# A change to a kernel

A Trainium2 kernel in Tile for eight cores. Each change is traced through the code before it is run; then its result is given, and at the end why.

## The inputs

From the reference program:

~~~python
D_MODEL = 1024
BATCH = 1
SEQ = 512
DEPTH = 2
GRID_W = 64
CTX_LEN = 256
EPS = 1e-6
D_BRANCH = D_MODEL // 2
N_BRANCH = 3
HEAD_DIM = 64
ATT_HEADS = D_BRANCH // HEAD_DIM
ATT_KV_HEADS = ATT_HEADS // 4
WINDOW = 128
ATT_BLOCK = 128
ROPE_BASE = 10000.0
HG_DK = 128
HG_HEADS = D_BRANCH // HG_DK
HG_DV = D_BRANCH // HG_HEADS
HG_CHUNK = 64
MLP_CHUNK = 128
MLP_GROUP_DIM = 128
MLP_GROUPS = D_BRANCH // MLP_GROUP_DIM
D_FF = -(-8 * D_MODEL // (3 * 256)) * 256
IN_SPLITS = (ATT_HEADS * HEAD_DIM, ATT_KV_HEADS * HEAD_DIM, ATT_KV_HEADS * HEAD_DIM,
             D_BRANCH, D_BRANCH, D_BRANCH, D_BRANCH, D_BRANCH,
             D_BRANCH, D_BRANCH, N_BRANCH * D_MODEL)
D_IN = sum(IN_SPLITS)
kernel_name = "hybrid_gated_parallel_dit_block"
_drawn_inputs = setup_float32
def setup_float32(seed: int = 0) -> dict:
    key = jax.random.key(0)
    ks = jax.random.split(key, 24)
    nrm = lambda k, shape, s: jax.random.normal(k, shape, jnp.float32) * s
    D = D_MODEL
    return {
        'x': nrm(ks[0], (BATCH, SEQ, D), 1.0),
        'c': nrm(ks[1], (BATCH, D), 1.0),
        'ctx': nrm(ks[2], (BATCH, CTX_LEN, D), 1.0),
        'c_ctx': nrm(ks[3], (D,), 1.0),
        'w_ada': nrm(ks[4], (DEPTH, D, 6 * D), 0.5 * D ** -0.5),
        'b_ada': nrm(ks[5], (DEPTH, 6 * D), 0.02),
        'norm1_g': 1.0 + nrm(ks[6], (DEPTH, D), 0.02),
        'norm2_g': 1.0 + nrm(ks[7], (DEPTH, D), 0.02),
        'w_in': nrm(ks[8], (DEPTH, D, D_IN), D ** -0.5),
        'attn_sink': nrm(ks[9], (DEPTH, ATT_HEADS), 1.0),
        'hg_lb_logits': nrm(ks[10], (DEPTH, 2, D_BRANCH), 1.0),
        'hg_norm_g': 1.0 + nrm(ks[11], (DEPTH, D_BRANCH), 0.02),
        'mlp_v_norm_g': 1.0 + nrm(ks[12], (DEPTH, D_BRANCH), 0.02),
        'mlp_v_norm_b': nrm(ks[13], (DEPTH, D_BRANCH), 0.02),
        'mlp_ws': nrm(ks[14], (DEPTH, MLP_GROUPS, MLP_CHUNK, MLP_CHUNK), MLP_CHUNK ** -0.5),
        'mlp_bs': 1.0 + nrm(ks[15], (DEPTH, MLP_GROUPS, MLP_CHUNK), 0.02),
        'w_branch': nrm(ks[16], (DEPTH, N_BRANCH, D_BRANCH, D), D_BRANCH ** -0.5),
        'w_out': nrm(ks[17], (DEPTH, D, D), D ** -0.5),
        'w_ffn_gate': nrm(ks[18], (DEPTH, D, D_FF), D ** -0.5),
        'w_ffn_up': nrm(ks[19], (DEPTH, D, D_FF), D ** -0.5),
        'w_ffn_down': nrm(ks[20], (DEPTH, D_FF, D), D_FF ** -0.5),
        'final_norm_g': 1.0 + nrm(ks[21], (D,), 0.02),
    }
def setup_float32(seed=0):
    import zlib
    import numpy as np
    out = dict(_drawn_inputs(seed))
    spreads = {}
    factors = {'ctx': 3.551,
     'norm1_g': 5.764,
     'norm2_g': 6.793,
     'attn_sink': 8.0,
     'hg_lb_logits': 8.0,
     'hg_norm_g': 8.0,
     'mlp_v_norm_g': 8.0,
     'mlp_v_norm_b': 8.0,
     'mlp_bs': 8.0,
     'final_norm_g': 2.743}
    for name, (base, spread) in spreads.items():
        noise = np.random.default_rng([zlib.crc32(name.encode()), seed]).standard_normal(out[name].shape)
        drawn = base * np.exp(spread * noise) if base else spread * noise
        out[name] = __import__('jax').numpy.asarray(drawn.astype(out[name].dtype))
    for name, factor in factors.items():
        out[name] = (out[name] * factor).astype(out[name].dtype)
    return out
def setup_inputs():
    return {k: jnp.asarray(v).astype(jnp.bfloat16) for k, v in setup_float32(0).items()}
~~~

## The kernel

This version passes the check below. Parts that the changes do not touch are left out, as marked.

~~~python
import numpy as np
import ml_dtypes
import concourse.bass as bass
from concourse import mybir
BF = mybir.dt.bfloat16
F32 = mybir.dt.float32
ALU = mybir.AluOpType
ACT = mybir.ActivationFunctionType
AX = mybir.AxisListType
G8 = [list(range(8))]
ALL = ("core_a", "core_b", "hbm")
EPS = 1e-6
# ... lines 13 to 26 left out
def _consts():
    i = np.arange(128)
    I, Pp = i[:, None], i[None, :]
# ... lines 30 to 49 left out
        lev.append(np.concatenate(blocks, axis=1))
        msk.append(np.concatenate(masks, axis=1))
# ... lines 52 to 66 left out
    ident = np.eye(128, dtype=np.float32)
# ... lines 68 to 70 left out
    misc = np.concatenate([sel, ident, mleft, mright], axis=1).astype(ml_dtypes.bfloat16)
# ... lines 72 to 83 left out
def kernel(tc, ins, outs):
# ... lines 85 to 97 left out
    with st:
        P1 = st.enter_context(tc.sbuf_pool(name="p1", bufs=1))
# ... lines 100 to 102 left out
        def bank(name, tag, dt=F32):
            return PS.tile([128, 512 if dt == F32 else 1024], dt, name=name, tag=tag, bufs=2)
        def bank2(name):
            return PS.tile([128, 2, 512], F32, name=name, tag="sp", bufs=1)
        def t1(shape, dt, name, **kw):
            return P1.tile(shape, dt, name=name, tag=name, **kw)
        def bc(ap, axis, shape):
            return ap.unsqueeze(axis).to_broadcast(shape)
# ... lines 111 to 114 left out
        mm = nc.tensor.matmul
        V = nc.vector
        A_ = nc.scalar
        def set_ln():
            A_.preload_act_table_set("natural_log_exp_and_others")
        def set_et():
            A_.preload_act_table_set("exp_and_others")
# ... lines 122 to 127 left out
        misc = t1([128, 640], BF, "misc")
        A_.dma_start(out=misc[:, 256:640], in_=misc_d[:, 256:640])
        A_.dma_start(out=vrow[0:8, :], in_=ins["c"][0].rearrange("(k p) -> k p", p=128))
        A_.dma_start(out=vrow[8:16, :], in_=ins["c_ctx"][:].rearrange("(k p) -> k p", p=128))
        A_.dma_start(out=vrow[16:18, :], in_=ins["b_ada"][0, bass.ds(pid * 256, 256)].rearrange("(k p) -> k p", p=128))
        A_.dma_start(out=vrow[18:34, :], in_=ins["norm1_g"][:].rearrange("l (k p) -> (l k) p", p=128))
        ident = misc[:, 256:384]
        mleft = misc[:, 384:512]
        mright = misc[:, 512:640]
        ADA = {"a": (0, 0, 2, "wbc", 16), "b": (0, 2048, 4, "SC", 66), "c": (1, 0, 6, "SA", 70)}
        wada = {}
        def load_ada(key, on=None):
            l, c0, nb, tg, _ = ADA[key]
# ... lines 141 to 145 left out
        brow = P1.tile([1, 772], BF, name="brow", tag="vn")
        wR = [None, None]
        wA = [None, None]
        wG = [None, None]
        def cols(l, dst, off, n, on=None):
            v = ins["w_in"][l].rearrange("(k p) n -> p k n", p=128)
            hold(nc.sync.dma_start(out=dst, in_=v[:, :, bass.ds(off, n)]), on)
        def load_winR(l, on=None):
# ... lines 154 to 159 left out
        def load_winV(l, on=None):
            cols(l, wR[l][:, :, 64:128], 3840 + pid * 64, 64, on)
            cols(l, wR[l][:, :, 0:64], 640 + d_kv * 64, 64, on)
        def load_winA(l, on=None):
# ... lines 164 to 172 left out
        def load_winG(l, on=None):
# ... lines 174 to 183 left out
        for (key, n) in (("mlp_bs", 128), ("mlp_v_norm_g", 64), ("mlp_v_norm_b", 64), ("hg_lb_logits", 128), ("attn_sink", 1)):
# ... lines 185 to 188 left out
        wsr = t1([128, 2, 128], BF, "wsr")
# ... lines 190 to 205 left out
            w = P1.tile([128, 8, 1024], BF, name=f"wo{l}", tag="SA")
# ... lines 207 to 225 left out
        ones1 = t1([1, 128], BF, "ones1")
# ... lines 227 to 234 left out
        SEG = [(0, 64, 0), (64, 96, 1)]
        xT = t1([128, 8, 96], F32, "xT")
        for h in range(2):
            pt = bank(f"xt{h}", "b1", BF)
# ... lines 239 to 242 left out
        def collect(groups, stream):
            sync = []
            for sends, acq in groups:
                sync += acq
            with tc.collective(replica_groups=G8, shared_outs=sync, sems=len(groups), stream=stream) as cc:
                tots = []
                for (sends, acq), rv in zip(groups, cc.sems):
                    tot = 0
                    for (o, i, mode) in sends:
                        if mode == "agk":
                            tot += cc.remote_dma_broadcast_einops(o, i, remote_sem=rv, repeat="R p k n -> S p k R n")
                        elif mode == "ag":
                            tot += cc.remote_dma_broadcast_einops(o, i, remote_sem=rv, repeat="R p f -> S p R f")
                        else:
                            tot += cc.remote_dma_broadcast_einops(o, i, remote_sem=rv, rearrange="R p S f -> S p R f")
                    tots.append(tot)
                for (sends, acq), rv, tot in zip(groups, cc.sems, tots):
                    cc.wait_inc(rv, tot, acquire=acq)
        adaS = [{}, {}]
        adav = {}
        def ada(key):
            l, c0, nb, _, bo_ = ADA[key]
            ps = bank(f"ada{key}", "pt")
            for i in range(nb):
                for k in range(8):
                    mm(ps[:, 2 * i:2 * i + 2], wada[key][:, k, i * 128:(i + 1) * 128], scT[:, k, :], start=(k == 0), stop=(k == 7))
            mine = P1.tile([128, 2 * nb], F32, name=f"adam{key}", tag=f"adam{key}")
            V.tensor_tensor(mine[:].rearrange("p (i w) -> p i w", w=2), ps[:, 0:2 * nb].rearrange("p (i w) -> p i w", w=2),
                            bc(vv(bo_, nb), 2, [128, nb, 2]), ALU.add)
            allv = P1.tile([128, 8, 2 * nb], F32, name=f"adaa{key}", tag=f"adaa{key}")
            collect([([(allv[:], mine[:], "ag")], [allv[:]])], "ada")
            adav[key] = allv[:].rearrange("p r (i w) -> p (r i) w", w=2).rearrange("p (v j) w -> p v j w", j=8)
        def ada_1(key):
            l = ADA[key][0]
            v = adav[key]
            A1 = P1.tile([128, 8, 2], F32, name=f"A1_{l}", tag=f"A1_{l}")
            V.scalar_tensor_tensor(A1[:], v[:, 1], 1.0, bc(n1g[l], 2, [128, 8, 2]), ALU.add, ALU.mult)
            adaS[l].update(A1=A1, B1=v[:, 0])
        def ada_2(key):
            l = ADA[key][0]
            v = adav[key]
            o = 0 if key == "b" else 2
            A2 = P1.tile([128, 8, 2], F32, name=f"A2_{l}", tag=f"A2_{l}")
            V.scalar_tensor_tensor(A2[:], v[:, o + 2], 1.0, bc(n2g[l], 2, [128, 8, 2]), ALU.add, ALU.mult)
            gg = P1.tile([128, 2, 8, 2], F32, name=f"gg_{l}", tag=f"gg_{l}")
            V.tensor_scalar(gg[:, 0], v[:, o], 0.5, None, ALU.mult)
            V.tensor_scalar(gg[:, 1], v[:, o + 3], 0.5, None, ALU.mult)
            adaS[l].update(A2=A2, B2=v[:, o + 1], g1=gg[:, 0], g2=gg[:, 1])
        def warm(n):
# ... lines 292 to 297 stand in the diff
            sq = P1.tile([128, 8, hi - lo], BF, name=f"sq{w}", tag=f"sq{w}")
            for h in range(2):
                A_.activation(sq[:, 4 * h:4 * h + 4], xT[:, 4 * h:4 * h + 4, lo:hi], ACT.Square)
            sqt[w] = sq
        def norm_rs(w):
            lo, hi, _ = SEG[w]
            n = hi - lo
            ps = bank("nps", "b1")
            for k in range(8):
                mm(ps[:, 0:n], onesD[:], sqt[w][:, k, :], start=(k == 0), stop=(k == 7))
            rs = P1.tile([128, n], F32, name=f"rs{w}", tag=f"rs{w}")
            rsqrt(rs[:], ps[:, 0:n])
            rst[w] = rs
        def norm_xa(w, A):
            lo, hi, _ = SEG[w]
            n = hi - lo
            xa = P1.tile([128, 8, n], F32, name=f"xa{w}", tag=f"xa{w}")
            V.tensor_tensor(xa[:], xT[:, :, lo:hi], bc(A[:, :, w], 2, [128, 8, n]), ALU.mult)
# ... lines 316 to 333 left out
        for w in range(2):
            lo, hi, _ = SEG[w]
# ... lines 336 to 338 left out
            V.tensor_tensor(hs[:], xT[:, :, lo:hi], bc(rst[w][:], 1, [128, 8, n]), ALU.mult)
            hraw.append(hs)
        vT = t1([128, 76], F32, "vT")
        pv = bank("pv", "pt", BF)
        nc.tensor.transpose(pv[:, 0:34], vrow[:], ident[0:34, 0:34])
# ... lines 344 to 349 left out
        cth = t1([128, 16], F32, "cth")
        A_.activation(cth[:], vv(0, 16), ACT.Exp, scale=-1.0)
        V.tensor_scalar(cth[:], cth[:], UMAX, 1.0, ALU.min, ALU.add)
        V.reciprocal(cth[:], cth[:])
# ... lines 354 to 360 stand in the diff
        hgh = t1([128, 2, 4], F32, "hgh")
        def late_vectors():
            pv = bank("pv", "pt", BF)
            nc.tensor.transpose(pv[:, 0:42], wrow[:], ident[0:42, 0:42])
            V.tensor_copy(vT[:, 34:76], pv[:, 0:42])
            V.tensor_scalar(hgh[:].rearrange("p l h -> p (l h)"), vv(50, 8), 0.5, None, ALU.mult)
        hT = [hx0, hc0]
        first = None
        def modulate(w, k, eng):
            h_ = hT[w]
            a_, b_ = adaS[0]["A1"][:, k, w:w + 1], adaS[0]["B1"][:, k, w:w + 1]
            if eng == "v":
                return V.tensor_scalar(h_[:, k, :], h_[:, k, :], a_, b_, ALU.mult, ALU.add)
            return A_.activation(h_[:, k, :], h_[:, k, :], ACT.Identity, scale=a_, bias=b_)
        for k in (0, 1, 2, 3, 4):
            first = modulate(0, k, "v")
        for k in (5, 6, 7):
            modulate(0, k, "a")
# ... lines 379 to 385 stand in the diff
                V.tensor_copy(bcs[:, o:o + n], pb[:, 0:n])
        bsb = [bcs[:, 0:128], bcs[:, 128:256]]
        vgb = [bcs[:, 256:320], bcs[:, 320:384]]
# ... lines 389 to 395 left out
        hold(nc.sync.dma_start(out=misc[:, 0:256], in_=misc_d[:, 0:256]), first)
# ... lines 397 to 412 left out
        def layer(l, hx, hc):
            need = l == 0
            S = adaS[l]
            W = 96 if need else 64
            LO = 0 if need else 2
            wr, wa = wR[l], wA[l]
            segs = SEG if need else SEG[:1]
            rv = P1.tile([128, 6, 256], BF, name="rv", tag="rv")
# ... lines 421 to 426 left out
            def lhs(tt, k):
                return hc[:, k, 128 * tt:128 * tt + 128] if tt < 2 else hx[:, k, 128 * (tt - 2):128 * (tt - 1)]
            def rowp(tt, tag):
                ps = bank("rowp", tag)
                for t in (tt, tt + 1):
                    o = (t - tt) * 256
                    for k in range(8):
                        i_ = mm(ps[:, o:o + 256], lhs(t, k), wr[:, k, 128:384], start=(k == 0), stop=(k == 7))
                        mark.setdefault("first", i_)
                        if tt < 2:
                            mark.setdefault("ctx", i_)
                pv_ = ps[:].rearrange("p (t n) -> p t n", t=2)
                A_.activation(u[:, tt:tt + 2, :], pv_[:, :, 128:256], ACT.Exp, scale=-1.0)
                V.tensor_copy(rv[:, tt:tt + 2, 128:256], pv_[:, :, 0:128])
            def rowv(a, b, tag):
                ps = bank("rowv", tag)
                for t in range(a, b):
# ... lines 444 to 451 stand in the diff
                if l == 1:
                    lu = P1.tile([128, 4, 128], F32, name="lu", tag="scr3", bufs=2)
# ... lines 454 to 471 stand in the diff
            rowp(2, "pa")
            if need:
                for k in (0, 1, 2, 3, 4):
                    modulate(1, k, "v")
                for k in (5, 6, 7):
                    modulate(1, k, "a")
# ... lines 478 to 498 stand in the diff
                load_br(1, mark["ctx"])
                load_wo(1, mark["ctx"])
                load_winG(1, mark["ctx"])
                load_brc(1, mark["ctx"])
            px = projx(wa, 0, "pa")
            xc = P1.tile([128, 512], BF, name="xc", tag="xc")
# ... lines 505 to 510 stand in the diff
                for tt in range(a, b):
                    nc.tensor.transpose(pk[:, (tt - a) * 128:(tt - a + 1) * 128], kr[:, tt, :], ident)
                A_.copy(kT[:, a * 128:b * 128], pk[:, 0:(b - a) * 128])
# ... lines 514 to 523 stand in the diff
            for tt in range(6):
                mm(pe_[:, 1, 256 + tt:257 + tt], nhi[:, tt, :], lev[:, 1152:1153], start=True, stop=True)
            ke = P1.tile([128, 6, 128], BF, name="ke", tag="ke")
            A_.activation(ke[:, 2:6, :], pe_[:, 0, :].rearrange("p (t n) -> p t n", t=4), ACT.Exp, scale=-1.0)
            A_.activation(ke[:, 0:2, :], pe_[:, 1, 0:256].rearrange("p (t n) -> p t n", t=2), ACT.Exp, scale=-1.0)
# ... lines 529 to 543 stand in the diff
            for dst, o, tg in ((aq, 0, "b1"), (ak, 128, "pa")):
                pr = bank("pr", tg)
                mm(pr[0:64, :], misc[:, o:o + 64], xc[:], start=True, stop=False)
                mm(pr[0:64, :], misc[:, o + 64:o + 128], xs[:], start=False, stop=True)
                A_.copy(dst[:], pr[0:64, :])
            pr = bank("pr", "pt")
            mm(pr[0:64, 0:256], misc[:, 128:192], qkc[:], start=True, stop=True)
            A_.copy(akc[:], pr[0:64, 0:256])
            ag_src = P1.tile([64, 8, 2, W], BF, name=f"ag_src{W}", tag="ag_src")
            c_src = P1.tile([128, 8, W], BF, name=f"c_src{W}", tag="c_src")
            o_src = P1.tile([128, 8, W], BF, name=f"o_src{W}", tag="o_src")
            g_src = P1.tile([128, 8, 3, W], BF, name=f"g_src{W}", tag="g_src")
            g_d = P1.tile([128, 8, 3, W], BF, name=f"g_d{W}", tag="g_d")
# ... lines 557 to 559 left out
            cuT = P1.tile([128, 768], BF, name="cuT", tag="cuT")
            tb = P1.tile([64, 768], F32, name="tb", tag="scr3", bufs=2)
            kvs = P1.tile([128, 6, 128], F32, name="kvs", tag="scr3", bufs=2)
            Sst = P1.tile([128, 6, 128], F32, name="Sst", tag="e1")
            Sin = P1.tile([128, 6, 128], BF, name="Sin", tag="Sin")
            GP = nc.gpsimd
            def states():
                for (a, b) in ((2, 6), (0, 2)):
# ... lines 568 to 574 stand in the diff
                    if i == 0:
                        V.memset(Sst[:, 0, :], 0.0)
                    if need or i >= 2:
                        GP.tensor_copy(Sin[:, bass.ds(ci, 1), :].rearrange("p a n -> p (a n)"), Sst[:, i, :])
                    if i < 5:
                        V.scalar_tensor_tensor(Sst[:, i + 1, :], Sst[:, i, :], Dt[:, bass.ds(ci, 1)],
                                               kvs[:, bass.ds(ci, 1), :].rearrange("p a n -> p (a n)"), ALU.mult, ALU.add)
            def f_bgcu(c):
                ps = projc(wa, 2, "b1") if c else projx(wa, 2, "b1")
# ... lines 584 to 591 stand in the diff
                A_.activation(g_src[:, :, b, lo:hi], ps[:, 0:n].rearrange("p (s w) -> p s w", s=8), ACT.Tanh, scale=0.5)
            def mlp_norm():
                sm = P1.tile([128, 6, 2], F32, name="sm", tag="sm")
                V.tensor_reduce(sm[:].rearrange("p t w -> p (t w)"), sta[:].rearrange("p r f -> p f r"), AX.X, ALU.add)
# ... lines 596 to 599 left out
                V.tensor_scalar(var[:], var[:], 0.0, EPS, ALU.max, ALU.add)
                nc.gpsimd.tensor_tensor(var[:], var[:], nhalf[:].to_broadcast([128, 6]), ALU.pow)
                mark["sm"], mark["var"] = sm, var
            def mlp_norm2():
                sm, var = mark["sm"], mark["var"]
                vn = P1.tile([128, 6, 64], F32, name="vn", tag="vn")
                V.tensor_tensor(vn[:], cvv, bc(sm[:, :, 0], 2, [128, 6, 64]), ALU.subtract)
                vb = P1.tile([128, 6, 64], BF, name="vb", tag="vb")
                V.tensor_tensor(vb[:], vn[:], bc(var[:], 2, [128, 6, 64]), ALU.mult)
                mark["vn"] = vb
            def mlp_norm3():
                vn = mark["vn"]
                V.tensor_tensor(vn[:], vn[:], bc(vgb[l], 1, [128, 6, 64]), ALU.mult)
                vnb = P1.tile([128, 6, 64], BF, name="vnb", tag="vnb")
                V.tensor_tensor(vnb[:], vn[:], bc(vbb[l], 1, [128, 6, 64]), ALU.add)
                mark["vnb"] = vnb
            def mlp_out():
                vnb = mark["vnb"]
                for (a, b, lo, hi) in ((2, 6, 0, 64), (0, 2, 64, 96)) if need else ((2, 6, 0, 64),):
# ... lines 619 to 635 stand in the diff
                qc = qT[:, tt * 128:(tt + 1) * 128]
                kc = kT[:, tt * 128:(tt + 1) * 128]
                for h in range(2):
                    pa = bank("parg", "pa")
                    mark["args"] = mm(pa[:], nhi[:, tt, :], lev[:, 512 * h:512 * h + 512], start=True, stop=True)
# ... lines 641 to 647 stand in the diff
                qc = qT[:, tt * 128:(tt + 1) * 128]
                kc = kT[:, tt * 128:(tt + 1) * 128]
                att = P2.tile([128, 8, 128], BF, name="att", tag="att")
                for h in range(2):
                    pt = bank("patt", "pt")
                    for a in range(4 * h, 4 * h + 4):
                        mm(pt[:, (a % 4) * 128:(a % 4 + 1) * 128], EK[:, a, :] if a < 7 else kc, EQ[:, a, :] if a < 7 else qc,
# ... lines 655 to 663 stand in the diff
                if tt < 2:
                    A_.activation(o_src[:, 4 * tt:4 * tt + 4, 64:96], po[:, 0:128].rearrange("p (s w) -> p s w", s=4), ACT.Copy, scale=QS)
                else:
                    A_.activation(o_src[:, 2 * (tt - 2):2 * (tt - 2) + 2, 0:64], po[:, 0:128].rearrange("p (s w) -> p s w", s=2), ACT.Copy, scale=QS)
            Pms, PTs = {}, {}
            def locs_of(qi):
                j = qi - 2
                return [t for t in (j - 1, j, j + 1) if 0 <= t < 4] if qi >= 2 else []
            def at_score(qi):
                j = qi - 2
                locs = locs_of(qi)
                qa = aq[:, j * 128:(j + 1) * 128] if qi >= 2 else qkc[0:64, qi * 128:(qi + 1) * 128]
                nk = len(locs) + 2
                sp = bank2("sp")
                sf = sp[:].rearrange("p a n -> p (a n)")
                if locs:
# ... lines 680 to 682 left out
                    mm(sf[:, 0:nl_], qa, ak[:, locs[0] * 128:locs[0] * 128 + nl_], start=True, stop=not (ml or mr), skip_group_check=True)
                    if ml:
                        mm(sf[:, 0:128], ident, mleft, start=False, stop=not mr, skip_group_check=True)
# ... lines 686 to 688 left out
                for u_ in range(2):
                    mm(sf[:, c0 + 128 * u_:c0 + 128 * u_ + 128], qa, akc[:, 128 * u_:128 * u_ + 128], start=True, stop=True)
                nkk = nk * 128
                mm(sf[:, nkk:nkk + 1], ones1[:], sink8[:, l:l + 1], start=True, stop=True)
                mx = P2.tile([128, 1], F32, name="mx", tag="mx")
                V.tensor_reduce(mx[:], sf[:, 0:nkk + 1], AX.X, ALU.max)
# ... lines 695 to 698 left out
                A_.activation(Pm[:, 0:nkk + 1], sf[:, 0:nkk + 1], ACT.Exp, bias=nb[:], scale=0.125, accum_out=den[:])
                Pms[qi] = (Pm, den, nkk)
            def at_norm(qi):
                Pm, den, nkk = Pms[qi]
                V.reciprocal(den[:], den[:])
                V.tensor_scalar(Pm[:, 0:nkk], Pm[:, 0:nkk], den[:], None, ALU.mult)
                Pms[qi] = Pm
            def at_tr(qi):
                nk = len(locs_of(qi)) + 2
                pp = bank("pp", "b1", BF)
                for a in range(nk):
                    nc.tensor.transpose(pp[:, a * 128:(a + 1) * 128], Pms[qi][:, a * 128:(a + 1) * 128], ident)
# ... lines 711 to 798 stand in the diff
            orr = P1.tile([128, 4, W], F32, name=f"orr{W}", tag="kT")
            bT = P1.tile([128, 4, W], BF, name=f"bT{W}", tag="xs")
            mT = P1.tile([128, 8, W], BF, name=f"mT{W}", tag="qT")
            odv = o_d[:].rearrange("p (h e) w -> p h e w", e=2)
            gdv = g_d[:].rearrange("p r b w -> p (r b) w").rearrange("p (b j) w -> p b j w", b=3)
            bgh = P1.tile([128, 4, W], F32, name=f"bgh{W}", tag="scr3", bufs=2)
            def ro_pre(w):
                lo, hi, _ = SEG[w]
                n = hi - lo
                V.tensor_tensor(bgh[:, :, lo:hi], ag_d[:].rearrange("p r b w -> p r b w")[:, 1:9:2, 1, lo:hi],
                                bc(hgh[:, l, :], 2, [128, 4, n]), ALU.mult)
            def ro_sum(w):
                lo, hi, _ = SEG[w]
                V.tensor_tensor(os_[:, :, lo:hi], odv[:, :, 0, lo:hi], odv[:, :, 1, lo:hi], ALU.add)
                V.tensor_tensor(osq[:, :, lo:hi], os_[:, :, lo:hi], os_[:, :, lo:hi], ALU.mult)
                V.tensor_tensor(os_[:, :, lo:hi], os_[:, :, lo:hi], bgh[:, :, lo:hi], ALU.mult)
            def ro_rs(w):
                lo, hi, _ = SEG[w]
                n = hi - lo
                ph = bank("ph", "b1")
                phv = ph[:, 0:4 * n].rearrange("p (h w) -> p h w", h=4)
                for h in range(4):
                    mm(phv[:, h], onesH[:], osq[:, h, lo:hi], start=True, stop=True)
                A_.activation(orr[:, :, lo:hi], phv, ACT.Ln, bias=epsT[:])
                A_.activation(orr[:, :, lo:hi], orr[:, :, lo:hi], ACT.Exp, scale=-0.5)
            def ro_b(w):
                lo, hi, _ = SEG[w]
                V.tensor_tensor(bT[:, :, lo:hi], os_[:, :, lo:hi], orr[:, :, lo:hi], ALU.mult)
            gms = {}
            def mg_ac(w, j0, jn, tag):
                lo, hi, _ = SEG[w]
# ... lines 830 to 840 left out
                def evac():
                    V.scalar_tensor_tensor(gm[:, 0, j0:j0 + jn], gdv[:, 0, j0:j0 + jn, lo:hi], 1.0, pyv[:, 0], ALU.add, ALU.mult)
                    V.scalar_tensor_tensor(gm[:, 1, j0:j0 + jn], gdv[:, 2, j0:j0 + jn, lo:hi], 1.0, pyv[:, 1], ALU.add, ALU.mult)
                    V.tensor_tensor(gm[:, 0, j0:j0 + jn], gm[:, 0, j0:j0 + jn], gm[:, 1, j0:j0 + jn], ALU.add)
                return evac
            def mg_b(w, tags):
                lo, hi, _ = SEG[w]
# ... lines 848 to 859 left out
            def resid(w, views, g):
                lo, hi, _ = SEG[w]
                n = hi - lo
                for (j0, jn, pv_) in views:
                    tmp = P1.tile([128, 8, n], F32, name=f"rt{w}", tag="scr3", bufs=2)
                    V.tensor_tensor(tmp[:, j0:j0 + jn], pv_, bc(g[:, j0:j0 + jn, w], 2, [128, jn, n]), ALU.mult)
                    V.tensor_tensor(xT[:, j0:j0 + jn, lo:hi], xT[:, j0:j0 + jn, lo:hi], tmp[:, j0:j0 + jn], ALU.add)
            def outp(w, nk, pick, g, tags, mid=None):
                lo, hi, _ = SEG[w]
                n = hi - lo
                jn = 8 // len(tags)
                for t_, tg in enumerate(tags):
                    p1_ = bank("pwo", tg)
                    v_ = p1_[:, 0:jn * n].rearrange("p (j w) -> p j w", j=jn)
                    for j in range(t_ * jn, t_ * jn + jn):
# ... lines 875 to 877 left out
                        if mid is not None and j == 1:
                            mid()
                    resid(w, [(t_ * jn, jn, v_)], g)
            def outp_parts(w, parts, pick, g, tags):
                n = SEG[w][1] - SEG[w][0]
                jn = 8 // len(tags)
                vs = [bank("pwo", tg)[:, 0:jn * n].rearrange("p (j w) -> p j w", j=jn) for tg in tags]
                for pi, (a, b) in enumerate(parts):
                    for t_ in range(len(tags)):
                        for j in range(t_ * jn, t_ * jn + jn):
                            for k in range(a, b):
                                lw, rh = pick(j, k)
                                mm(vs[t_][:, j - t_ * jn], lw, rh, start=(pi == 0 and j == t_ * jn and k == a),
# ... lines 891 to 893 left out
            def wout(w):
                lo, hi, _ = SEG[w]
                outp(w, 8, lambda j, k: (wo[l][:, k, j * 128:(j + 1) * 128], mT[:, k, lo:hi]), S["g1"], (("pt", "pt"), ("b1",))[w])
            ev0 = mg_ac(0, 0, 4, "pt")
            for w in range(len(segs)):
                ro_pre(w)
# ... lines 900 to 916 stand in the diff
            if need:
                mg_b(1, ("b1",))
            xa = norm_xa(0, S["A2"])
# ... lines 920 to 922 left out
            if need:
                wout(1)
                norm_sq(1)
# ... lines 926 to 932 stand in the diff
            for (lo, hi, w) in segs:
                n = hi - lo
                N = 8 * n
# ... lines 936 to 939 left out
                for i in range(3):
                    M = 128 if i < 2 else 96
                    pg = bank("pg", "pa")
                    pu = bank("pu", "pt")
                    for (pp_, gu) in ((pg, 0), (pu, 1)):
                        for k in range(8):
                            i_ = mm(pp_[0:M, 0:N], wg[l][:, k, gu, i * 128:i * 128 + M], hsrc[:, k, :], start=(k == 0), stop=(k == 7))
                            if ffirst is None and (gu == 1 or not need):
# ... lines 948 to 950 left out
                    th = P2.tile([128, 512], F32, name="th", tag="E")
                    A_.activation(th[0:M, 0:N], pg[0:M, 0:N], ACT.Tanh, scale=0.5)
                    V.scalar_tensor_tensor(th[0:M, 0:N], th[0:M, 0:N], 1.0, pg[0:M, 0:N], ALU.add, ALU.mult)
# ... lines 954 to 966 left out
            set_ln()
            def down(w, mid=None):
# ... lines 969 to 972 left out
                outp(w, 24, pick, S["g2"], (("b1", "b1"), ("pa", "pt"))[w], mid) if need else outp_parts(w, ((0, 16), (16, 24)), pick, S["g2"], ("b1", "b1"))
            down(0)
            if not need:
# ... lines 976 to 980 left out
            def mid():
                norm_rs(0)
                res.append(norm_send(0, xa, S1["B1"]))
            down(1, mid)
            hx = res[0]
            norm_sq(1)
# ... lines 987 to 992 stand in the diff
        norm_sq(0)
        xa = P1.tile([128, 8, 64], F32, name="xa0", tag="xa0")
        V.tensor_tensor(xa[:], xT[:, :, 0:64], bc(fng, 2, [128, 8, 64]), ALU.mult)
# ... lines 996 to 998 left out
        for h in range(2):
            V.tensor_tensor(fo[:, 4 * h:4 * h + 4], xa[:, 4 * h:4 * h + 4], bc(rst[0][:], 1, [128, 4, 64]), ALU.mult)
            pf = bank("pf", "b1", BF)
            for k in range(4):
                nc.tensor.transpose(pf[0:64, k * 128:(k + 1) * 128], fo[:, 4 * h + k, :], ident)
            fr = P1.tile([64, 512], BF, name=f"fr{h}", tag=("xc", "xs")[h])
            if h == 0:
                A_.copy(fr[:], pf[0:64, 0:512])
# ... lines 1007 to 1009 left out
            groups.append(([(fa[:], fr[:], "ag")], [fa[:]], fa))
        collect([g_[0:2] for g_ in groups], "main")
        for h in range(2):
            (nc.sync, nc.scalar)[h].dma_start(out=outs[0][0].rearrange("(r p) n -> p r n", r=8)[:, :, 512 * h:512 * h + 512], in_=groups[h][2][:])
~~~

## The check

Each version is built for the chip and then run in the instruction-level simulator with its race detector on. The run must end, and the outputs must be finite and agree with the reference within bounds. A version can fail by a data race, a semaphore race, a deadlock, NaN or inf, wrong values, a read of memory that it has not written, or a refusal by the build. The simulator fills memory that was never written with NaN and refuses most reads of bytes that still belong to an earlier tile. Tile gives a tile its slot at its first write; tiles of one tag take their slots in the order in which the code first writes them, while other ready work may be reordered; a deadlock over slots is found when the kernel is built.

## Change 1, to the kernel above

~~~diff
--- before.py
+++ after.py
@@ -292,6 +292,10 @@
             pz = bank("pz", "b1")
             for _ in range(n):
                 mm(pz[:], ident, lev[:, 0:512], start=True, stop=True)
+        def warm0(n):
+            pz = bank("pz", "b1")
+            for _ in range(n):
+                mm(pz[:, 0:384], ident, misc[:, 256:640], start=True, stop=True)
         sqt, rst = {}, {}
         def norm_sq(w):
             lo, hi, _ = SEG[w]
@@ -354,7 +358,9 @@
         scT = t1([128, 8, 2], BF, "scT")
         V.tensor_tensor(scT[:].rearrange("p k w -> p w k"), cth[:].rearrange("p (w k) -> p w k", w=2),
                         vv(0, 16).rearrange("p (w k) -> p w k", w=2), ALU.mult)
+        warm0(8)
         ada("a")
+        warm0(13)
         hx0 = gather(0, hraw[0])
         hc0 = gather(1, hraw[1])
         ada_1("a")
@@ -379,7 +385,6 @@
         bcs = t1([128, 768], BF, "bcs")
         sink8 = t1([1, 2], BF, "sink8")
         def row_consts():
-            V.tensor_scalar(sink8[:], brow[0:1, 768:770], 8.0, None, ALU.mult)
             for (o, n) in ((0, 512), (512, 256)):
                 pb = bank("pbc", "b1")
                 mm(pb[:, 0:n], ones1[:], brow[0:1, o:o + n], start=True, stop=True)
@@ -444,8 +449,8 @@
                     o = (t - a) * 128
                     for k in range(8):
                         mm(ps[:, o:o + 128], lhs(t, k), wr[:, k, 0:128], start=(k == 0), stop=(k == 7))
-                V.tensor_copy(rv[:, a:b, 0:128], ps[:, 0:(b - a) * 128].rearrange("p (t n) -> p t n", n=128))
-            def fgate(a, b):
+                return lambda: V.tensor_copy(rv[:, a:b, 0:128], ps[:, 0:(b - a) * 128].rearrange("p (t n) -> p t n", n=128))
+            def fgate(a, b, hook=None):
                 n = b - a
                 V.tensor_scalar(u[:, a:b], u[:, a:b], UMAX, None, ALU.min)
                 A_.activation(nl[:, a:b], u[:, a:b], ACT.Ln, bias=1.0)
@@ -454,18 +459,22 @@
                     V.tensor_tensor(lu[:, 0:n], u[:, a:b], bc(lbv[:], 1, [128, n, 128]), ALU.mult)
                 A_.activation(e1[:, a:b], nl[:, a:b], ACT.Exp, scale=-1.0)
                 if l == 1:
+                    if hook is not None:
+                        hook()
                     A_.activation(lu[:, 0:n], lu[:, 0:n], ACT.Ln, bias=1.0)
                     V.tensor_tensor(nl[:, a:b], nl[:, a:b], lu[:, 0:n], ALU.subtract)
                     V.tensor_tensor(e1[:, a:b], e1[:, a:b], bc(olb[:], 1, [128, n, 128]), ALU.mult)
                 V.tensor_copy(nhi[:, a:b], nl[:, a:b])
+                if hook is not None and l == 0:
+                    hook()
                 V.tensor_tensor(kr[:, a:b], u[:, a:b], e1[:, a:b], ALU.mult)
             def projx(w_, ct, tag):
-                px = bank("px", tag)
+                px = bank("px", tag) if isinstance(tag, str) else tag
                 for k in range(8):
                     mm(px[:], w_[:, k, ct * 128:(ct + 1) * 128], hx[:, k, :], start=(k == 0), stop=(k == 7))
                 return px
             def projc(w_, ct, tag):
-                pc = bank("pc", tag)
+                pc = bank("pc", tag) if isinstance(tag, str) else tag
                 for k in range(8):
                     mm(pc[:, 0:256], w_[:, k, ct * 128:(ct + 1) * 128], hc[:, k, :], start=(k == 0), stop=(k == 7))
                 return pc
@@ -478,21 +487,26 @@
             rowp(4, "pt")
             fgate(2, 6)
             rowp(0, "pa")
-            fgate(0, 2)
-            set_et()
             qT = P1.tile([128, 768], BF, name="qT", tag="qT")
             tq = P1.tile([128, 768], F32, name="tq", tag="scr3", bufs=2)
-            def qsilu(ps, a, b):
-                A_.activation(tq[:, a:b], ps[:, 0:b - a], ACT.Tanh, scale=0.5)
-                V.scalar_tensor_tensor(qT[:, a:b], tq[:, a:b], 1.0, ps[:, 0:b - a], ALU.add, ALU.mult)
-            qsilu(projx(wa, 1, "b1"), 256, 768)
-            rowv(2, 6, "pt")
-            if need:
-                qsilu(projc(wa, 1, "b1"), 0, 256)
-            rowv(0, 2, "pt")
-            if need:
-                row_consts()
-                late_vectors()
+            qp = bank2("qp")
+            projx(wa, 1, qp[:, 0, :])
+            ev_va = rowv(2, 6, "pt")
+            if need:
+                projc(wa, 1, qp[:, 1, :])
+            ev_vb = rowv(0, 2, "pt")
+            if need:
+                V.tensor_scalar(sink8[:], brow[0:1, 768:770], 8.0, None, ALU.mult)
+            fgate(0, 2, ev_va)
+            ev_vb()
+            set_et()
+            def qtanh(a, b, h):
+                A_.activation(tq[:, a:b], qp[:, h, 0:b - a], ACT.Tanh, scale=0.5)
+            def qmul(a, b, h):
+                V.scalar_tensor_tensor(qT[:, a:b], tq[:, a:b], 1.0, qp[:, h, 0:b - a], ALU.add, ALU.mult)
+            qtanh(256, 768, 0)
+            if need:
+                qtanh(0, 256, 1)
             if need:
                 load_winR(1, None)
             else:
@@ -505,6 +519,9 @@
             xs = P1.tile([128, 512], BF, name="xs", tag="xs")
             V.tensor_tensor(xc[:], px[:], cs[:, 0:512], ALU.mult)
             V.tensor_tensor(xs[:], px[:], cs[:, 512:1024], ALU.mult)
+            qmul(256, 768, 0)
+            if need:
+                qmul(0, 256, 1)
             kT = P1.tile([128, 768], BF, name="kT", tag="kT")
             for (a, b) in ((2, 6), (0, 2)) if need else ((2, 6),):
                 pk = bank("pk", "b1", BF)
@@ -514,10 +531,6 @@
             pc = projc(wa, 0, "pt")
             qkc = P1.tile([128, 256], BF, name="qkc", tag="qkc")
             A_.copy(qkc[:], pc[:, 0:256])
-            pw = bank("pw", "b1", BF)
-            nc.tensor.transpose(pw[:, 0:128], wsr[:, l, :], ident)
-            wsT = P1.tile([128, 128], BF, name="wsT", tag="wsT")
-            V.tensor_copy(wsT[:], pw[:, 0:128])
             pe_ = bank2("pend")
             mm(pe_[:, 0, :], lev[:, 1024:1152], nhi[:, 2:6, :], start=True, stop=True)
             mm(pe_[:, 1, 0:256], lev[:, 1024:1152], nhi[:, 0:2, :], start=True, stop=True)
@@ -529,15 +542,6 @@
             Dt = P1.tile([128, 6], F32, name="Dt", tag="Dt")
             A_.activation(Dt[:], pe_[:, 1, 256:262], ACT.Exp, scale=-1.0)
             V.tensor_tensor(ke[:], ke[:], kr[:], ALU.mult)
-            stt = P1.tile([128, 12], F32, name="stt", tag="stt")
-            sv = stt[:].rearrange("p (t w) -> p t w", w=2)
-            cvv = rv[:, :, 64:128]
-            V.tensor_reduce(sv[:, :, 0], cvv, AX.X, ALU.add)
-            sta = P1.tile([128, 8, 12], F32, name="sta", tag="sta")
-            sqf = P1.tile([128, 6, 64], F32, name="sqf", tag="scr3", bufs=2)
-            V.tensor_tensor(sqf[:], cvv, cvv, ALU.mult)
-            V.tensor_reduce(sv[:, :, 1], sqf[:], AX.X, ALU.add)
-            collect([([(sta[:], stt[:], "ag")], [sta[:]])], "stat")
             aq = P1.tile([64, 512], BF, name="aq", tag="aq")
             ak = P1.tile([64, 512], BF, name="ak", tag="ak")
             akc = P1.tile([64, 256], BF, name="akc", tag="akc")
@@ -568,7 +572,7 @@
                     kvp = bank("kvp", "pt")
                     for tt in range(a, b):
                         mm(kvp[:, (tt - a) * 128:(tt - a + 1) * 128], ke[:, tt, :], rv[:, tt, 128:256], start=True, stop=True)
-                    V.tensor_copy(kvs[:, a:b, :], kvp[:, 0:(b - a) * 128].rearrange("p (t n) -> p t n", n=128))
+                    A_.copy(kvs[:, a:b, :], kvp[:, 0:(b - a) * 128].rearrange("p (t n) -> p t n", n=128))
             def states_rec():
                 for i in range(6):
                     ci = vslot[i]
@@ -584,8 +588,8 @@
                 n, t0, lo, hi = (256, 0, 64, 96) if c else (512, 256, 0, 64)
                 A_.copy(cuT[64:128, t0:t0 + n], ps[64:128, 0:n])
                 A_.activation(tb[:, t0:t0 + n], ps[0:64, 0:n], ACT.Tanh, scale=0.5)
-                V.scalar_tensor_tensor(ag_src[:, :, 1, lo:hi], tb[:, t0:t0 + n].rearrange("p (s w) -> p s w", s=8), 1.0,
-                                       ps[0:64, 0:n].rearrange("p (s w) -> p s w", s=8), ALU.add, ALU.mult)
+                post.append(lambda: V.scalar_tensor_tensor(ag_src[:, :, 1, lo:hi], tb[:, t0:t0 + n].rearrange("p (s w) -> p s w", s=8), 1.0,
+                                                           ps[0:64, 0:n].rearrange("p (s w) -> p s w", s=8), ALU.add, ALU.mult))
             def f_gate(b, c):
                 ps = projc(wG[l], b, "b1") if c else projx(wG[l], b, "b1")
                 n, lo, hi = (256, 64, 96) if c else (512, 0, 64)
@@ -619,17 +623,14 @@
                     n = b - a
                     pm = bank("pm", "pt")
                     for tt in range(a, b):
-                        mm(pm[64:128, (tt - a) * 128:(tt - a + 1) * 128], vnb[:, tt, :], wsT[:], start=True, stop=True)
-                    def evac(a=a, b=b, lo=lo, hi=hi, n=n, pm=pm):
-                        mt = P1.tile([128, 4, 128], BF, name="mt", tag="mt")
-                        V.tensor_tensor(mt[64:128, 0:n, :], pm[64:128, 0:n * 128].rearrange("p (t n) -> p t n", n=128),
-                                        bc(bsb[l][64:128], 1, [64, n, 128]), ALU.add)
-                        V.tensor_tensor(c_src[64:128, :, lo:hi], mt[64:128, 0:n, :].rearrange("p t (s w) -> p (t s) w", w=hi - lo),
-                                        cuT[64:128, a * 128:b * 128].rearrange("p (s w) -> p s w", s=8), ALU.mult)
-                    post.append(evac)
+                        mm(pm[64:128, (tt - a) * 128:(tt - a + 1) * 128], vnb[:, tt, :], wsT[:], start=True, stop=False)
+                        mm(pm[64:128, (tt - a) * 128:(tt - a + 1) * 128], ones1[:, 0:64], bsb[l][0:1], start=False, stop=True)
+                    post.append(lambda a=a, b=b, lo=lo, hi=hi, n=n, pm=pm: V.tensor_tensor(
+                        c_src[64:128, :, lo:hi], pm[64:128, 0:n * 128].rearrange("p (s w) -> p s w", s=8),
+                        cuT[64:128, a * 128:b * 128].rearrange("p (s w) -> p s w", s=8), ALU.mult))
             post = []
             Es, EQs, EKs, atts = {}, {}, {}, {}
-            def hg_args(tt, kv_eng):
+            def hg_args(tt):
                 E = P2.tile([128, 8, 128], BF, name="E", tag="E")
                 EQ = P2.tile([128, 8, 128], BF, name="EQ", tag="EQ")
                 EK = P2.tile([128, 7, 128], BF, name="EK", tag="EK")
@@ -641,7 +642,7 @@
                     A_.activation(E[:, 4 * h:4 * h + 4].rearrange("p a n -> p (a n)"), pa[:], ACT.Exp, scale=-1.0)
                     V.tensor_tensor(EQ[:, 4 * h:4 * h + 4], E[:, 4 * h:4 * h + 4], bc(qc, 1, [128, 4, 128]), ALU.mult)
                     m = 4 - h
-                    kv_eng.tensor_tensor(EK[:, 4 * h:4 * h + m], E[:, 4 * h:4 * h + m], bc(kc, 1, [128, m, 128]), ALU.mult)
+                    V.tensor_tensor(EK[:, 4 * h:4 * h + m], E[:, 4 * h:4 * h + m], bc(kc, 1, [128, m, 128]), ALU.mult)
                 EQs[tt], EKs[tt] = EQ, EK
             def hg_att(tt):
                 EQ, EK = EQs[tt], EKs[tt]
@@ -655,9 +656,14 @@
                            start=True, stop=True)
                     V.tensor_tensor(att[:, 4 * h:4 * h + 4].rearrange("p a n -> p (a n)"), pt[:], msk[:, 512 * h:512 * h + 512], ALU.mult)
                 atts[tt] = att
-            def hg_out(tt):
+            obk = {}
+            def obank(key):
+                if key not in obk:
+                    obk[key] = bank("po", "b1")
+                return obk[key]
+            def hg_out(tt, key):
                 att, EQ = atts[tt], EQs[tt]
-                po = bank("po", "b1")
+                po = obank(key)
                 for a in range(8):
                     mm(po[:, 0:128], rv[:, tt, 128:256], att[:, a, :], start=(a == 0), stop=False)
                 mm(po[:, 0:128], Sin[:, tt, :], EQ[:, 7, :], start=False, stop=True)
@@ -711,88 +717,98 @@
                 PT = P2.tile([128, 640], BF, name="PT", tag="PT")
                 A_.copy(PT[:, 0:nk * 128], pp[:, 0:nk * 128])
                 PTs[qi] = PT
-            def at_out(qi):
+            def at_out(qi, key):
                 j = qi - 2
                 tiles = [t + 2 for t in locs_of(qi)] + [0, 1]
                 nk = len(tiles)
-                po = bank("pao", "b1")
+                po = obank(key)
                 for a, t in enumerate(tiles):
-                    mm(po[0:64, 0:128], rv[:, t, 0:64], PTs[qi][:, a * 128:(a + 1) * 128], start=(a == 0), stop=(a == nk - 1))
+                    mm(po[0:64, 128:256], rv[:, t, 0:64], PTs[qi][:, a * 128:(a + 1) * 128], start=(a == 0), stop=(a == nk - 1))
                 if qi < 2:
-                    A_.copy(ag_src[:, 4 * qi:4 * qi + 4, 0, 64:96], po[0:64, 0:128].rearrange("p (s w) -> p s w", s=4))
+                    A_.copy(ag_src[:, 4 * qi:4 * qi + 4, 0, 64:96], po[0:64, 128:256].rearrange("p (s w) -> p s w", s=4))
                 else:
-                    A_.copy(ag_src[:, 2 * j:2 * j + 2, 0, 0:64], po[0:64, 0:128].rearrange("p (s w) -> p s w", s=2))
-            if need:
-                F1 = {0: lambda: f_bgcu(0), 1: lambda: f_gate(0, 0), 2: lambda: f_gate(1, 0), 3: lambda: f_gate(2, 0), 4: lambda: f_gate(0, 1)}
-                F2 = {0: lambda: f_bgcu(1), 1: lambda: (ada("b"), ada("c")), 3: mlp_out, 4: lambda: f_gate(1, 1)}
+                    A_.copy(ag_src[:, 2 * j:2 * j + 2, 0, 0:64], po[0:64, 128:256].rearrange("p (s w) -> p s w", s=2))
+            if need:
+                F1 = {0: lambda: f_bgcu(0), 1: lambda: f_gate(0, 0), 2: lambda: f_gate(1, 0), 3: lambda: f_gate(2, 0), 4: lambda: f_gate(0, 1),
+                      5: lambda: (f_gate(1, 1), f_gate(2, 1))}
+                F2 = {0: lambda: f_bgcu(1), 1: lambda: (ada("b"), ada("c"), row_consts(), late_vectors())}
                 order = (2, 3, 4, 5, 0, 1)
-                nrm = 0
             else:
-                F1 = {0: lambda: f_bgcu(0), 1: lambda: f_gate(0, 0), 2: lambda: f_gate(1, 0)}
-                F2 = {2: mlp_out}
+                F1 = {0: lambda: f_bgcu(0), 1: lambda: f_gate(0, 0), 2: lambda: f_gate(1, 0), 3: lambda: f_gate(2, 0)}
+                F2 = {}
                 order = (2, 3, 4, 5)
-                nrm = 0
             at_score(order[0])
-            hg_args(order[0], V)
+            at_norm(order[0])
+            hg_args(order[0])
             states()
-            at_norm(order[0])
-            states_rec()
+            pw = bank("pw", "b1", BF)
+            nc.tensor.transpose(pw[:, 0:128], wsr[:, l, :], ident)
+            wsT = P1.tile([128, 128], BF, name="wsT", tag="wsT")
+            V.tensor_copy(wsT[:], pw[:, 0:128])
+            stt = P1.tile([128, 12], F32, name="stt", tag="stt")
+            sv = stt[:].rearrange("p (t w) -> p t w", w=2)
+            cvv = rv[:, :, 64:128]
+            V.tensor_reduce(sv[:, :, 0], cvv, AX.X, ALU.add)
+            sta = P1.tile([128, 8, 12], F32, name="sta", tag="sta")
+            sqf = P1.tile([128, 6, 64], F32, name="sqf", tag="scr3", bufs=2)
+            V.tensor_tensor(sqf[:], cvv, cvv, ALU.mult)
+            V.tensor_reduce(sv[:, :, 1], sqf[:], AX.X, ALU.add)
+            collect([([(sta[:], stt[:], "ag")], [sta[:]])], "stat")
             if need:
                 load_wg(0, mark["args"])
                 load_br(0, mark["args"])
                 load_brc(0, mark["args"])
             for i, tt in enumerate(order):
                 last = i == len(order) - 1
-                for p_ in post:
-                    p_()
-                post.clear()
                 if i == 1 and not need:
                     load_wg(1, mark["args"])
                 if i == 2:
                     load_wd(l, 0, mark["args"])
-                if i in F1:
-                    F1[i]()
+                F1[i]()
+                hg_att(tt)
                 at_tr(tt)
-                if not last:
+                if last:
+                    set_ln()
+                else:
                     at_score(order[i + 1])
-                if i > 0:
-                    hg_out(order[i - 1])
-                hg_att(tt)
-                if not last:
+                if i == 3:
+                    mlp_out()
+                for p_ in post:
+                    p_()
+                post.clear()
+                if i == 1:
+                    hg_out(order[0], 0)
+                if last:
+                    at_out(tt, i)
+                    hg_out(tt, i)
+                else:
+                    if i > 0:
+                        hg_out(tt, i)
                     at_norm(order[i + 1])
-                    hg_args(order[i + 1], GP)
-                at_out(tt)
-                if i == nrm:
+                    hg_args(order[i + 1])
+                    at_out(tt, i)
+                if i == 0:
+                    states_rec()
+                if i == 1:
                     mlp_norm()
-                if i == nrm + 1:
+                if i == 2:
                     mlp_norm2()
-                if i == nrm + (2 if need else 1):
                     mlp_norm3()
                 if i in F2:
                     F2[i]()
                 if need and i == 4:
                     ada_2("b")
-            if need:
-                f_gate(2, 1)
-                hg_out(order[-1])
-            else:
-                px = bank("px", "b1")
-                for k in range(8):
-                    mm(px[:], wG[l][:, k, 256:384], hx[:, k, :], start=(k == 0), stop=(k == 7))
-                    if k == 4:
-                        hg_out(order[-1])
-                A_.activation(g_src[:, :, 2, 0:64], px[:].rearrange("p (s w) -> p s w", s=8), ACT.Tanh, scale=0.5)
-            set_ln()
+            warm(4)
             if need:
                 load_wo(0, mark["first"])
                 load_winA(1, None)
             collect([
+                ([(g_d[:].rearrange("p r b w -> p r (b w)"), g_src[:].rearrange("p r b w -> p r (b w)"), "a2a")], [g_d[:]]),
                 ([(ag_d[0:64, 1:9].rearrange("p r b w -> p r (b w)"), ag_src[:].rearrange("p r b w -> p r (b w)"), "a2a"),
                   (ag_d[64:128, 0:8].rearrange("p r b w -> p r (b w)"), ag_src[:].rearrange("p r b w -> p r (b w)"), "a2a"),
                   (c_d[0:64, 1:9], c_src[64:128], "a2a"),
                   (c_d[64:128, 0:8], c_src[64:128], "a2a")], [ag_d[:], c_d[:]]),
                 ([(o_d[:], o_src[:], "a2a")], [o_d[:]]),
-                ([(g_d[:].rearrange("p r b w -> p r (b w)"), g_src[:].rearrange("p r b w -> p r (b w)"), "a2a")], [g_d[:]]),
             ], "main")
             os_ = P1.tile([128, 4, W], F32, name=f"os{W}", tag="kr")
             osq = P1.tile([128, 4, W], BF, name=f"osq{W}", tag="xc")
@@ -900,17 +916,16 @@
             ro_sum(0)
             ro_rs(0)
             ev1 = mg_ac(0, 4, 4, "pt")
-            if need:
-                ro_sum(1)
-                ro_rs(1)
+            ev0()
             ro_b(0)
             ev2 = mg_ac(1, 0, 8, "pa") if need else None
-            ev0()
             ev1()
+            if need:
+                ro_sum(1)
             mg_b(0, ("pa", "b1"))
             if need:
+                ro_rs(1)
                 ro_b(1)
-            if need:
                 ev2()
             wout(0)
             norm_sq(0)
@@ -926,7 +941,7 @@
                 xa = norm_xa(1, S["A2"])
                 norm_rs(1)
                 hc2 = norm_send(1, xa, S["B2"])
-            warm(4 if need else 11)
+            warm(4 if need else 22)
             set_et()
             fds = []
             ffirst = None
@@ -987,6 +1002,7 @@
             xa = norm_xa(1, S1["A1"])
             norm_rs(1)
             hc = norm_send(1, xa, S1["B1"])
+            warm(3)
             return hx, hc
         hx, hc = layer(0, *hT)
         layer(1, hx, hc)
~~~

### Trace

1. Hunks in order.
- `warm0`: new `b1` bank `pz`, matmuls on `misc[:, 256:640]`; called with 8 and 13 around `ada("a")`.
- `row_consts`: loses the `sink8` line, which moves to the layer body.
- `rowv`: returns its copy into `rv` as a lambda; `fgate` gains `hook`.
- `projx`/`projc`: accept a PSUM slice; `qp` is a new tile of tag `sp`; `qsilu` splits into `qtanh` and `qmul`.
- `row_consts()` and `late_vectors()` leave the layer head. They reappear in `F2[1]`, after `ada("b")` and `ada("c")`.
- `pw`/`wsT` and the `stt`/`sqf`/`sta` statistics move after `states()`; `kvs` is copied by ScalarE.
- `f_bgcu`: its multiply goes to `post`. `mlp_out`: the bias enters through a K=1 matmul, and `mt` goes.
- `hg_args`: VectorE only. `hg_out` and `at_out` share one `b1` bank per key, columns 0:128 and 128:256.
- Main loop reordered; `g_d` becomes the first collective group; evacuations move; `warm` counts change.

2. `warm0`. Operands `ident` = `misc[:, 256:384]` and `misc[:, 256:640]` are both filled by `A_.dma_start(out=misc[:, 256:640], ...)`, issued earlier under the same tile. The output is 384 fp32 columns, 1536 bytes, inside one 2 KiB bank. `pz` is never read, so it is released after its last matmul. Closed.

3. `hook`. Is `ev_va` called exactly once? At l=0 the line `if hook is not None and l == 0` runs it; at l=1 the nested one does. `fgate(2, 6)` passes none, and `ev_vb()` follows. The `pt` banks are rowp(4), rowv(2,6), rowv(0,2): the third takes the first's slot after rowp's two evacuations. Closed.

4. `qp`. Does `pe_ = bank2("pend")`, also tag `sp` with one slot, wait for something behind it? It waits for the last `qmul`, which needs `tq` and `qp` only, both written earlier in the code. At l=1 only half 0 is written and only half 0 is read. `qmul` takes one PSUM tensor, `qp`, and one SBUF tensor, `tq`, which the Trainium skill's PSUM page allows for VectorE. Closed.

5. Tag `scr3`, two slots. The order is now tq, kvs, sqf, tb (lu, lu ahead of them at l=1). sqf takes tq's slot. tb takes the slot that sqf frees after its `tensor_reduce`, while kvs lives to `states_rec` at the end of i=0. No cycle.

6. Tag `b1`, two slots, l=0. At i=0: f_bgcu(0)'s bank A, released by `post` in the same trip; pp B; `obank(0)` C; then F2[0]'s f_bgcu(1) bank D. At i=1 `f_gate(0, 0)` wants E while C waits for `hg_out(order[0], 0)` and D waits for `post`, both later in the code. Is it a cycle? D's multiply reads only `tb` and D, both complete without E, so it is ready work and may be scheduled ahead; E then takes D's slot. pp of i=1 takes E's slot after its tanh. The last trip has keys 4 then 5, each released by its two copies. No deadlock follows.

7. Shared bank. `hg_out` starts with `start=(a == 0)` in columns 0:128, `at_out` likewise in 128:256. At i=0 the order is at_out, then hg_out at i=1; in the middle, at i=3, hg_out then at_out; at the last trip at_out then hg_out. Each group finishes before the other starts in code order. A later start clears bits and not data, by the Trainium skill's PSUM page, so a finished group keeps its sums. Closed.

8. `sink8`. Its read of `brow[0:1, 768:770]` now precedes `at_score`, which uses `sink8[:, l:l + 1]`. `brow` shares tag `vn` with `mlp_norm2`'s tile; `row_consts` reads `brow` at the end of i=1 and `vn` is first written at i=2. `vgb`, `vbb` and `bsb` are consumed at i=2 and i=3, after `bcs` is filled. Closed.

9. `mlp_out`. `ones1[:, 0:64]` is [1, 64] and `bsb[l][0:1]` is [1, 128]; the output is partitions 64:128, the same range as the first matmul, start False. `c_src` views agree: 512 columns as 8 by 64, and 256 as 8 by 32. Closed.

10. `late_vectors`. Who writes `vT` columns 34:76? `vT` has 76 columns. The head transposes 34 rows of `vrow` (`pv[:, 0:34]`). The printed writer of the rest is `V.tensor_copy(vT[:, 34:76], pv[:, 0:42])` inside `late_vectors`. Who reads them? `ADA` gives "b" offset 66 with 4 columns and "c" offset 70 with 6 columns. `ada` computes `V.tensor_tensor(mine..., ps..., bc(vv(bo_, nb), 2, ...), ALU.add)`. The body of `vv` is left out, but `vv(50, 8)` is used directly after the 34:76 copy and `vv(0, 16)` after the head, so `vv(o, n)` is `vT[:, o:o+n]`; 66+4 = 70 and 70+6 = 76 match the width exactly.

11. The new order is `F2 = {... 1: lambda: (ada("b"), ada("c"), row_consts(), late_vectors())}`. A Python tuple evaluates left to right. `ada("b")` emits the read of `vT[:, 66:70]`, `ada("c")` the read of `vT[:, 70:76]`, and only the fourth element emits the copy into 34:76. Before the change `late_vectors()` ran at the layer head, ahead of both.

12. Can the scheduler put the write first? Dependencies follow the traced access history, so the read is recorded with no producer for those columns and the later copy is a write after read, held behind it. By that dependency the copy stays after the read on every schedule. `vT` already has its slot, since columns 0:34 are written, so the slot rule does not stop the build. The bytes at 66:76 are never written before the read.

13. Consequence: the `mine` tiles of "b" and "c" depend on that read, `collect` broadcasts them, and `ada_2("b")` would carry them into `A2`, `B2`, `g1`, `g2` and then `xT`. The bad read itself comes first, at i=1 of layer 0.

14. Remaining places. `hgh` is used by `ro_pre` after the loop and is filled by then. `mlp_norm3` multiplies `vb` at i=2, after `mlp_norm2` in the same trip. The collective groups keep each source with its own destination and acquire list. `ev0`, `ev1`, `ev2` still precede the `mg_b` or `wout` of their own segment.

15. Weighing: slots, banks and shapes close. The one fault is certain on every schedule: the ada biases of "b" and "c" are read from `vT[:, 66:76]` before `late_vectors` writes them. The forecast is a read of never-written memory.

Verdict before the run: it reads memory that it has not written, or goes out of bounds (chance of passing: 4 in 100).

### Result

The version deadlocked.

~~~text
concourse.bass_interp.DeadlockException: Deadlock detected!
Tile wo0_1209 (needed by I-1210, InstDMACopy from kernel.py::209) is waiting for a slot of tag 'SA' of pool 'p1' (bufs=1); all of that tag's slots are held by wadac_307.
Tile px_703 (needed by I-704, InstMatmult from kernel.py::474) is waiting for a slot of tag 'b1' of pool 'ps' (bufs=2); all of that tag's slots are held by pc_692, po_674.
If the tiles on a line above must be live at the same time, raise bufs= for their tag or give some of them another tag.
Core 0, ins I-705, InstMatmult from kernel.py::474 deadlocked waiting for instruction I-704, InstMatmult from kernel.py::474 to start in instruction I-705
Core 0, ins I-706, InstMatmult from kernel.py::474 deadlocked waiting for instruction I-705, InstMatmult from kernel.py::474 to start in instruction I-706
Core 0, ins I-712, InstActivation from kernel.py::596 deadlocked waiting for instruction I-711, InstMatmult from kernel.py::474 to complete in instruction I-712
Core 0, ins I-715, InstMatmult from kernel.py::655 deadlocked waiting for instruction I-711, InstMatmult from kernel.py::474 to start in instruction I-715
Core 0, ins I-716, InstMatmult from kernel.py::655 deadlocked waiting for instruction I-715, InstMatmult from kernels/tile
~~~

## Trying a fix

The message has `px_703`, the bank of `f_gate(0, 0)` at i=1, waiting for tag `b1`, whose two slots are held by `po_674` (`obank(0)`) and `pc_692` (`f_bgcu(1)` in `F2[0]`). The first ends with `hg_out(order[0], 0)`, the second with the multiply that the change moved to `post`. Both are traced after `px_703`'s first write. I-715, of `hg_att`, waits behind I-711, and the `post` loop follows `hg_att`. Step 6 saw this wait but relied on the multiply being scheduled ahead; the run shows that it was not. `wo0_1209` waits for `wadac_307`, because `ada("c")` comes later still. A repair must trace `pc_692`'s last read before i=1; running it inside `F2[0]` keeps the shared bank and segment 0's deferral. Steps 10 to 13 hold a second fault: `late_vectors` must precede `ada("b")` and `ada("c")`.

~~~diff
--- before.py
+++ after.py
@@ -732,5 +732,5 @@
                 F1 = {0: lambda: f_bgcu(0), 1: lambda: f_gate(0, 0), 2: lambda: f_gate(1, 0), 3: lambda: f_gate(2, 0), 4: lambda: f_gate(0, 1),
                       5: lambda: (f_gate(1, 1), f_gate(2, 1))}
-                F2 = {0: lambda: f_bgcu(1), 1: lambda: (ada("b"), ada("c"), row_consts(), late_vectors())}
+                F2 = {0: lambda: (f_bgcu(1), post.pop()()), 1: lambda: (late_vectors(), ada("b"), ada("c"), row_consts())}
                 order = (2, 3, 4, 5, 0, 1)
             else:
~~~

`post` is empty before `F2[0]`, so `pop` returns exactly the multiply of `f_bgcu(1)`. Its bank is then free before `f_gate(0, 0)`; `pp` of i=1 follows the gate's tanh, and `obank(1)` follows `hg_out(order[0], 0)`. `vT[:, 66:76]` is written before both ada reads, and `brow` is still read before `vn`. The risk is a fault the deadlock hid: the tag of `wrow` and the slot count of `att` rest on left-out lines. Chance of passing: 77 in 100.

The patched version passed the check.

The run confirms that the version with this one-line patch builds and passes, though it was not run on a chip. It cures the slot deadlock and gives up only the context multiply's deferral to trip 1. "A repair must trace `pc_692`'s last read before i=1" is too strong: by slot count, a separate bank for `hg_out(order[0], 0)` would do, which was not run. The `late_vectors()` move was not tested alone.

## Why change 1 failed

The deciding rule comes from the message: a tile whose tag's slots are all held must wait, so a release that stands behind the waiting write cannot help, whether in the same engine's order or behind another engine's instruction that needs work after that write. Before the change, `hg_out` and `at_out` took separate banks, each emptied by its own copies, and `f_bgcu` multiplied at once, so no `b1` bank stayed open across a trip. That VectorE held the multiply behind `att`'s is likely, not printed.

On a chip. The build stops while the instructions are being ordered, so no program exists and nothing reaches a chip.

The trace in hindsight. Step 6 found the right cycle and closed it wrongly: "it is ready work and may be scheduled ahead; E then takes D's slot". That other ready work may be reordered is a permission; the step treated it as a guarantee that the multiply would move.

Step 6 also says "The last trip has keys 4 then 5"; it uses key 5 only, since key 4 ends in trip 4.

The fault in steps 10 to 13 is supported by the printed offsets 66 and 70, though the body of `vv` is left out, and the patched version moves `late_vectors()` to the front. No run showed it, because the build stopped first. Step 15's "slots, banks and shapes close" is false too: it rests on step 6, and the `b1` slots do not close, so this was not "the one fault". The verdict rightly expected a failure but named the wrong kind.

To carry over. When a change postpones the last read of a tile, list the tiles that hold the slots of its tag at each first write of that tag which the read now follows. If all of the slots are released only by code that follows that write, count it as a deadlock risk and do not close it on permitted reordering.
